# A change to a kernel

A Trainium2 kernel in raw Bass for eight cores. Each change is traced through the code before it is run; then its result is given, and at the end why.

## The inputs

From the reference program:

~~~python
D_MODEL = 1024
BATCH = 1
SEQ = 2048
DEPTH = 1
D_CONV = D_MODEL
CONV_WIDTH = 3
HEAD_DIM = 64
N_HEADS = D_MODEL // HEAD_DIM
N_KV_HEADS = 2
GROUP = N_HEADS // N_KV_HEADS
D_ATTN = N_HEADS * HEAD_DIM
D_KV = N_KV_HEADS * HEAD_DIM
WINDOW = 128
BLOCK = WINDOW
ROPE_THETA = 10000.0
RMS_EPS = 1e-6
SPLITS = (D_CONV, D_CONV, D_CONV, D_CONV, D_ATTN, D_KV, D_KV, D_ATTN, D_MODEL, D_MODEL)
D_IN = int(sum(SPLITS))
SPLIT_IDX = [int(s) for s in np.cumsum(SPLITS)[:-1]]
kernel_name = "hybrid_shortconv_swa_sink_gated_merge"
_drawn_inputs = setup_inputs
def setup_inputs(seed: int = 0) -> dict:
    key = jax.random.key(seed)
    ks = jax.random.split(key, 10)
    f32 = jnp.float32
    x = jax.random.normal(ks[0], (BATCH, SEQ, D_MODEL), f32)
    g_pre = 1.0 + 0.05 * jax.random.normal(ks[1], (DEPTH, D_MODEL), f32)
    g_post = 1.0 + 0.05 * jax.random.normal(ks[2], (DEPTH, D_MODEL), f32)
    w_in = jax.random.normal(ks[3], (DEPTH, D_MODEL, D_IN), f32) * D_MODEL ** -0.5
    w_conv = jax.random.normal(ks[4], (DEPTH, CONV_WIDTH, D_CONV), f32) * CONV_WIDTH ** -0.5
    sinks = 0.5 * jax.random.normal(ks[5], (DEPTH, N_HEADS), f32)
    w_proj_conv = jax.random.normal(ks[6], (DEPTH, D_CONV, D_MODEL), f32) * D_CONV ** -0.5
    w_proj_attn = jax.random.normal(ks[7], (DEPTH, D_ATTN, D_MODEL), f32) * D_ATTN ** -0.5
    w_out = jax.random.normal(ks[8], (DEPTH, D_MODEL, D_MODEL), f32) * D_MODEL ** -0.5
    return {"x": x, "g_pre": g_pre, "g_post": g_post, "w_in": w_in, "w_conv": w_conv,
            "sinks": sinks, "w_proj_conv": w_proj_conv, "w_proj_attn": w_proj_attn, "w_out": w_out}
def setup_inputs(seed=0):
    import zlib
    import numpy as np
    out = dict(_drawn_inputs(seed))
    spreads = {}
    factors = {'sinks': 8.0}
    for name, (base, spread) in spreads.items():
        noise = np.random.default_rng([zlib.crc32(name.encode()), seed]).standard_normal(out[name].shape)
        drawn = base * np.exp(spread * noise) if base else spread * noise
        out[name] = __import__('jax').numpy.asarray(drawn.astype(out[name].dtype))
    for name, factor in factors.items():
        out[name] = (out[name] * factor).astype(out[name].dtype)
    return out
~~~

## The kernel

This version passes the check below. Parts that the changes do not touch are left out, as marked.

~~~python
from contextlib import ExitStack
import numpy as np
import concourse.bass as bass
from concourse import mybir
F32 = mybir.dt.float32
F32R = mybir.dt.float32r
ACT = mybir.ActivationFunctionType
ALU = mybir.AluOpType
P = 128
CORES = 8
SEQ, D = 2048, 1024
KT = D // P
T = SEQ // CORES
TT = T // P
HALO = P
TILES = TT + 1
HEADS, HD, KVH = 16, 64, 2
UNIT_HEADS = 4
BLOCKS = TT
STEPS = HEADS // UNIT_HEADS * BLOCKS
EPS = 1e-6
MASKED = -1e30
TAPS = 3
HALF = 512
COLS = 1024
KV, Q, CONV, ZA, GATES, YAB, Y, UNITS = 0, 2, 10, 42, 50, 66, 82, 90
SLABS = KT // 2
Y_ORDER = [(0, 0), (0, 1), (1, 0), (1, 1), (0, 2), (0, 3), (1, 2), (1, 3)]
RAW_PAIRS = 3
BUFS = 5
AHEAD = 4
RING = 4
USE_KV, USE_Q = 0, TILES
USE_CONV = USE_Q + 2 * TT
USE_ZA = USE_CONV + 4 * KT
USE_GATES = USE_ZA + KT
USE_YAB = USE_GATES + 4 * TT
USE_MERGED = USE_YAB + 4 * TT
def scores_after(step):
    return CONV + 2 + 4 * step
def build(nc, x, weights, g_pre, g_post, w_conv, sinks, tables, masks, out):
    ctx = ExitStack()
    with ctx:
        def sbuf(name, shape, dtype=F32):
            return ctx.enter_context(nc.sbuf_tensor(name, shape, dtype))
        def sem(name):
            return ctx.enter_context(nc.semaphore(name))
        def f32(ap):
            return ap.bitcast(F32)
        w_raw = sbuf("w_raw", [P, RAW_PAIRS, 2, COLS])
        w_hi = sbuf("w_hi", [P, BUFS, COLS], F32R)
        w_lo = sbuf("w_lo", [P, BUFS, COLS], F32R)
        h_both = sbuf("h_both", [P, 2, KT, HALO + T], F32R)
        x_rows = sbuf("x_rows", [P, TT, D])
        qu = sbuf("qu", [P, HEADS, T], F32R)
        kk = sbuf("kk", [P, KVH, 2, HALO + T], F32R)
        vv = sbuf("vv", [P, TILES, KVH, 2 * HD], F32R)
        ua_hi = sbuf("ua_hi", [P, KT, T], F32R)
        ua_lo = sbuf("ua_lo", [P, KT, T], F32R)
        conv = sbuf("conv", [P, KT, T])
        zc = sbuf("zc", [P, KT, T])
        att = sbuf("att", [P, KT, T])
        gates = sbuf("gates", [P, 2, TT, D])
        prob = sbuf("prob", [P, 2, UNIT_HEADS, 2 * P])
        pt_hi = sbuf("pt_hi", [P, 2, UNIT_HEADS, P], F32R)
        pt_lo = sbuf("pt_lo", [P, 2, UNIT_HEADS, P], F32R)
        otmp = sbuf("otmp", [P, 2, P])
        conv_c = sbuf("conv_c", [P, 2, T + 2])
        conv_u = sbuf("conv_u", [P, T + 2])
        conv_y = sbuf("conv_y", [P, T])
        rope = sbuf("rope", [P, TILES, 2, HD])
        mask = sbuf("mask", [P, BLOCKS + 1, 2 * P])
        ident = sbuf("ident", [P, P])
        taps = sbuf("taps", [P, KT, TAPS])
        sink = sbuf("sink", [P, HEADS])
        rowmax = sbuf("rowmax", [P, 2, UNIT_HEADS])
        negmax = sbuf("negmax", [P, 2, UNIT_HEADS])
        sinkd = sbuf("sinkd", [P, 2, UNIT_HEADS])
        rowsum = sbuf("rowsum", [P, 2, UNIT_HEADS])
        denom = sbuf("denom", [P, 2, UNIT_HEADS])
        rden = sbuf("rden", [P, 2, UNIT_HEADS])
        x_mean = sbuf("x_mean", [P, TILES])
        x_rstd = sbuf("x_rstd", [P, TILES])
        y_mean = sbuf("y_mean", [P, 2, TT])
        y_left = sbuf("y_left", [P, TT])
        y_rstd = sbuf("y_rstd", [P, TT])
        eps = sbuf("eps", [P, 1])
        power = sbuf("power", [P, 1])
        gpre_cols = sbuf("gpre_cols", [P, KT])
        carrier = sbuf("carrier", [P, 1])
        flat_gates = gates[:, :, :, :].rearrange("p m t d -> p (m t) d")
        x_normed_rows = flat_gates[:, 0:TILES, :]
        za_sig, za_rows = (gates[:, 1, t, :].rearrange("p (a n) -> p a n", a=2) for t in (1, 0))
        gpre_wide = prob[:, 0, :, :].rearrange("p h k -> p (h k)").rearrange("p (c n) -> p c n", n=P)
        gpost = prob[:, 1, :, :].rearrange("p h k -> p (h k)")
        halo_rows = zc[:, 0:SLABS, :].rearrange("p a n -> p (a n)")
        y_rows = zc[:, :, :].rearrange("p (t a) n -> p t (a n)", t=TT)
        att_rows = att[:, :, :].rearrange("p (r a) n -> p r (a n)", a=2)
        conv_rows = conv[:, :, :].rearrange("p (r a) n -> p r (a n)", a=2)
        rotated_q = [att_rows[:, 0, :], att_rows[:, 1, :], conv_rows[:, 2, :], conv_rows[:, 3, :]]
        rotated_k, rotate_tmp = att_rows[:, 3, :], att_rows[:, 2, :]
        ub_hi, ub_lo = qu[:, 0:KT, :], qu[:, KT:2 * KT, :]
        h_lo, h_hi = h_both[:, 0, :, :], h_both[:, 1, :, :]
        m_hi, m_lo = h_hi[:, :, 0:T], h_lo[:, :, 0:T]
        pt_hi_flat, pt_lo_flat = (a[:, :, :, :].rearrange("p s h n -> p (s h n)") for a in (pt_hi, pt_lo))
        zeros = qu[:, 0:2, :]
        def input_rows(t):
            return halo_rows if t == 0 else x_rows[:, t - 1, :]
        ring_ps = ctx.enter_context(nc.psum_tensor("ring_ps", [P, RING, HALF], F32))
        side_ps = ctx.enter_context(nc.psum_tensor("side_ps", [P, 4, HALF], F32))
        s_ps = side_ps[:, 0:2, :].rearrange("p k n -> p (k n)").rearrange("p (h k) -> p h k", h=UNIT_HEADS)
        pt_flat, q_flat, o_flat = side_ps[:, 0:2, :].rearrange("p k n -> p (k n)"), side_ps[:, 2, :], side_ps[:, 3, :]
        pt_ps = pt_flat.rearrange("p (s h n) -> p s h n", s=2, h=UNIT_HEADS)
        q_ps = q_flat.rearrange("p (c n) -> p c n", n=P)
        o_ps = o_flat.rearrange("p (h n) -> p h n", h=UNIT_HEADS)
        k_ps = o_flat[:, 0:TILES * P].rearrange("p (t n) -> p t n", n=P)
        m_ps = [[q_ps, o_ps], [ring_ps[:, (USE_MERGED + t) % RING, :].rearrange("p (c n) -> p c n", n=P)
                               for t in range(TT)]]
        def rows_ps(t):
            first = 2 * (t % 2)
            return side_ps[:, first:first + 2, :].rearrange("p k n -> p (k n)").rearrange("p (c n) -> p c n", n=P)
        gpre = ring_ps[:, RING - 2:RING, :].rearrange("p k n -> p (k n)")
        def bank(use):
            return ring_ps[:, use % RING, :]
        def bank_parts(use):
            return bank(use).rearrange("p (a n) -> p n a", a=2)
        def y_bank(half, t):
            return side_ps[:, TT * half + t, :]
        x_loaded = [sem(f"x_loaded{t}") for t in range(TILES)]
        gpre_loaded = sem("gpre_loaded")
        ident_loaded = sem("ident_loaded")
        consts_loaded = sem("consts_loaded")
        gpost_loaded = sem("gpost_loaded")
        kv_loaded = [sem(f"kv_loaded{i}") for i in range(KV, Q)]
        w_loaded = [sem(f"w_loaded{i}") for i in range(RAW_PAIRS)]
        w_hi_ready = sem("w_hi_ready")
        w_lo_ready = sem("w_lo_ready")
        unit_done = sem("unit_done")
        bank_free = [sem(f"bank_free{i}") for i in range(RING)]
        zeros_set = sem("zeros_set")
        root_consts_set = sem("root_consts_set")
        gpre_widened = sem("gpre_widened")
        gpre_ready = sem("gpre_ready")
        x_mean_ready = sem("x_mean_ready")
        x_rstd_ready = sem("x_rstd_ready")
        x_normed = sem("x_normed")
        h_transposed = sem("h_transposed")
        h_hi_ready = sem("h_hi_ready")
        h_ready = sem("h_ready")
        kv_ready = sem("kv_ready")
        v_hi_ready = sem("v_hi_ready")
        rope_parts = sem("rope_parts")
        roped = sem("roped")
        k_transposed = sem("k_transposed")
        k_hi_ready = sem("k_hi_ready")
        k_ready = sem("k_ready")
        q_transposed = sem("q_transposed")
        q_hi_ready = sem("q_hi_ready")
        q_ready = sem("q_ready")
        scores_ready = sem("scores_ready")
        scores_used = sem("scores_used")
        negmax_ready = sem("negmax_ready")
        exp_done = sem("exp_done")
        denom_ready = sem("denom_ready")
        rden_ready = sem("rden_ready")
        probs_ready = sem("probs_ready")
        pt_transposed = sem("pt_transposed")
        pt_hi_ready = sem("pt_hi_ready")
        pt_lo_ready = sem("pt_lo_ready")
        o_ready = sem("o_ready")
        o_moved = sem("o_moved")
        o_added = sem("o_added")
        conv_c_ready = sem("conv_c_ready")
        tap_done = sem("tap_done")
        conv_bg_ready = sem("conv_bg_ready")
        conv_gated = sem("conv_gated")
        z_sig = sem("z_sig")
        ua_mixed = sem("ua_mixed")
        ua_hi_ready = sem("ua_hi_ready")
        ua_ready = sem("ua_ready")
        za_summed = sem("za_summed")
        za_sig_ready = sem("za_sig_ready")
        za_gate_ready = sem("za_gate_ready")
        ub_gated = sem("ub_gated")
        ub_hi_ready = sem("ub_hi_ready")
        ub_ready = sem("ub_ready")
        merged = sem("merged")
        m_transposed = sem("m_transposed")
        m_hi_ready = sem("m_hi_ready")
# ... lines 190 to 198 left out
        N_CONSTS = 4 * 16
        def token_cols(t):
            return slice(t * P, (t + 1) * P)
        def own_cols(t):
            return slice(HALO + t * P, HALO + (t + 1) * P)
        block = ctx.enter_context(nc.Block())
        @block.sync
        def _(sp):
            def load_pair(pair):
                sp.dma_start(w_raw[:, pair % RAW_PAIRS, :, :], weights[pair].rearrange("p (a n) -> p a n", a=2))\
                    .then_inc(w_loaded[pair % RAW_PAIRS], 16)
            def load_x(t):
                sp.dma_start(input_rows(t), x[t * P:(t + 1) * P, :]).then_inc(x_loaded[t], 16)
# ... lines 212 to 219 left out
            sp.dma_start(rope[:, :, :, :], tables.rearrange("p (t a d) -> p t a d", t=TILES, a=2))\
                .then_inc(consts_loaded, 16)
            sp.dma_start(mask[:, :, :], masks[:, P:].rearrange("p (b k) -> p b k", b=BLOCKS + 1))\
                .then_inc(consts_loaded, 16)
            sp.dma_start(taps[:, :, :], w_conv).then_inc(consts_loaded, 16)
# ... lines 225 to 231 left out
            for t in range(TT):
                for half in range(2):
                    cols = slice(half * HALF, (half + 1) * HALF)
                    sp.wait_ge(y_summed, 2 * t + half + 1)
                    sp.dma_start(out[t * P:(t + 1) * P, cols], y_rows[:, t, cols]).then_inc(out_stored, 16)
            sp.wait_ge(out_stored, TT * 2 * 16)
        @block.tensor
        def _(pe):
            def wait_weights(unit):
                pe.wait_ge(w_lo_ready, unit + 1)
            def parts(unit, k_tiles):
                return [w[:, unit % BUFS, :].rearrange("p (a n) -> p a n", a=k_tiles) for w in (w_hi, w_lo)]
            def wait_bank(use):
                if use >= RING:
                    pe.wait_ge(bank_free[use % RING], use // RING)
            def feature_unit(unit, dst, cols):
                wait_weights(unit)
                hi, lo = parts(unit, KT)
                for kt in range(KT):
                    for n, (w, moving) in enumerate(((lo, h_hi), (hi, h_lo), (hi, h_hi))):
                        ins = nc.tensor.matmul(dst, w[:, kt, :], moving[:, kt, cols],
                                               start=kt == 0 and n == 0, stop=kt == KT - 1 and n == 2)
                ins.then_inc(unit_done, 1)
            def wide_unit(unit, use):
                wait_weights(unit)
                wait_bank(use)
                hi, lo = parts(unit, KT)
                own = slice(HALO, HALO + T)
                for kt in range(KT):
                    both = (bank(use).rearrange("p (a n) -> p a n", a=2), hi[:, kt, :], h_both[:, :, kt, own])
                    small = (bank(use)[:, 0:T], lo[:, kt, :], h_hi[:, kt, own])
                    for n, (dst, w, moving) in enumerate((small, both) if kt else (both, small)):
                        ins = nc.tensor.matmul(dst, w, moving, start=kt == 0 and n == 0, stop=kt == KT - 1 and n == 1)
                ins.then_inc(unit_done, 1)
            def slab(unit, s, t, dst, a_hi, a_lo, cols):
                hi, lo = parts(unit, 2)
                for a in range(2):
                    kt = 2 * s + a
                    for n, (left, w) in enumerate(((a_lo, hi), (a_hi, lo), (a_hi, hi))):
                        ins = nc.tensor.matmul(dst, left[:, kt, cols], w[:, a, :],
                                               start=kt == 0 and n == 0, stop=kt == KT - 1 and n == 2)
                return ins
            def slab_unit(unit, s, use, a_hi, a_lo, cols_of):
                wait_weights(unit)
                for t in range(TT):
                    if s == 0:
                        wait_bank(use + t)
                    ins = slab(unit, s, t, bank(use + t), a_hi, a_lo, cols_of(t))
                ins.then_inc(unit_done, 1)
            def warm_up(count):
                for _ in range(count):
                    nc.tensor.matmul(bank(USE_KV), zeros[:, 0, 0:P], zeros.rearrange("p a n -> p (a n)"),
                                     start=True, stop=True)
            def spread_gain():
                pe.wait_ge(ident_loaded, 16)
                pe.wait_ge(gpre_widened, 1)
                for c in range(KT):
                    ins = nc.tensor.transpose(gpre[:, c * P:(c + 1) * P], gpre_wide[:, c, :], ident[:, :])
                ins.then_inc(gpre_ready, 1)
            def transpose_h(t, half):
                pe.wait_ge(x_normed, 2 * t + half + 1)
                if t >= 2:
                    pe.wait_ge(h_ready, 2 * (t - 2) + half + 1)
                for c in range(half * SLABS, (half + 1) * SLABS):
                    ins = nc.tensor.transpose(rows_ps(t)[:, c, :], x_normed_rows[:, t, c * P:(c + 1) * P], ident[:, :])
                ins.then_inc(h_transposed, 1)
            def kv_tile(t, unit):
                dst = bank(USE_KV + t)[:, 0:2 * KVH * HD]
                hi, lo = parts(unit, SLABS)
                if t == 0:
                    pe.wait_ge(w_hi_ready, unit + 1)
                for left, left_ready in ((h_hi, h_hi_ready), (h_lo, h_ready)):
                    pe.wait_ge(left_ready, 2 * t + unit + 1)
                    for a in range(SLABS):
                        kt = SLABS * unit + a
                        nc.tensor.matmul(dst, left[:, kt, token_cols(t)], hi[:, a, :],
                                         start=left is h_hi and kt == 0, stop=False)
                if t == 0:
                    wait_weights(unit)
                for a in range(SLABS):
                    kt = SLABS * unit + a
                    ins = nc.tensor.matmul(dst, h_hi[:, kt, token_cols(t)], lo[:, a, :],
                                           start=False, stop=kt == KT - 1)
                if unit == Q - 1:
                    ins.then_inc(kv_ready, 1)
                elif t == TILES - 1:
                    ins.then_inc(unit_done, 1)
            def transpose_k():
                pe.wait_ge(roped, TILES)
                for t in range(TILES):
                    ins = nc.tensor.transpose(k_ps[:, t, :], rotated_k[:, token_cols(t)], ident[:, :])
                ins.then_inc(k_transposed, 1)
            def transpose_q(n):
                pe.wait_ge(roped, TILES + n + 1)
                if n > 0:
                    pe.wait_ge(q_ready, n)
                for c in range(HALF // P):
                    ins = nc.tensor.transpose(q_ps[:, c, :], rotated_q[n][:, c * P:(c + 1) * P], ident[:, :])
                ins.then_inc(q_transposed, 1)
            def scores(u):
                g, b = divmod(u, BLOCKS)
                if u == 0:
                    pe.wait_ge(k_ready, 1)
                if u > 0:
                    pe.wait_ge(scores_used, u)
                if u > 1:
                    pe.wait_ge(pt_lo_ready, u - 1)
                pe.wait_ge(q_ready, TT * (g // 2) + b + 1)
                for head in range(UNIT_HEADS):
                    for part in (1, 0):
                        ins = nc.tensor.matmul(s_ps[:, head, :], qu[:, UNIT_HEADS * g + head, token_cols(b)],
                                               kk[:, g // 2, part, b * P:(b + 2) * P], start=part == 1, stop=part == 0)
                ins.then_inc(scores_ready, 1)
            def transpose_p(u):
                pe.wait_ge(probs_ready, u + 1)
                pe.wait_ge(scores_used, min(u + 2, STEPS))
                if u > 0:
                    pe.wait_ge(pt_lo_ready, u)
                for side in range(2):
                    for head in range(UNIT_HEADS):
                        ins = nc.tensor.transpose(pt_ps[:, side, head, :], prob[:, u % 2, head, side * P:(side + 1) * P],
                                                  ident[:, :])
                ins.then_inc(pt_transposed, 1)
            def values(u):
                g, b = divmod(u, BLOCKS)
                pe.wait_ge(pt_lo_ready, u + 1)
                if u == 0:
                    for t in range(TILES):
                        pe.wait_ge(bank_free[(USE_KV + t) % RING], 1)
                if u > 0:
                    pe.wait_ge(o_added, u)
                for n in range(4):
                    side, pt = n // 2, (pt_lo, pt_hi)[n % 2]
                    ins = nc.tensor.matmul(o_flat, vv[:, b + side, g // 2, :],
                                           pt[:, side, :, :].rearrange("p h n -> p (h n)"), start=n == 0, stop=n == 3)
                ins.then_inc(o_ready, 1)
            def attention(unit):
                for u in range(STEPS):
                    behind = unit - scores_after(u)
                    if behind == 7:
                        transpose_p(u)
                    if behind == 9:
                        values(u)
                    if behind == 0:
                        scores(u)
            def transpose_merged(half, t):
                pe.wait_ge(merged, TT * half + t + 1)
                if half == 0 and t == 0:
                    pe.wait_ge(q_ready, 2 * TT)
                if half == 0 and t == 1:
                    pe.wait_ge(o_added, STEPS)
                if half == 1:
                    wait_bank(USE_MERGED + t)
                for c in range(HALF // P):
                    ins = nc.tensor.transpose(m_ps[half][t][:, c, :],
                                              gates[:, 0, t, half * HALF + c * P:half * HALF + (c + 1) * P], ident[:, :])
                ins.then_inc(m_transposed, 1)
            pe.wait_ge(zeros_set, 1)
            warm_up(7)
            spread_gain()
            warm_up(3)
            for half in range(2):
                transpose_h(0, half)
            for t in range(TILES):
                kv_tile(t, 0)
                if t + 1 < TILES:
                    for half in range(2):
                        transpose_h(t + 1, half)
                kv_tile(t, 1)
            for unit in range(Q, CONV):
                half, s = divmod(unit - Q, SLABS)
                slab_unit(unit, s, USE_Q + TT * half, h_hi, h_lo, own_cols)
                if unit == Q + 2:
                    transpose_k()
                if unit >= CONV - TT:
                    transpose_q(unit - CONV + TT)
            for unit in range(CONV, ZA):
                c, which = divmod(unit - CONV, 4)
                use = USE_CONV + unit - CONV
                if which < 2:
                    wait_bank(use)
                    feature_unit(unit, bank(use)[:, 0:T + 2], slice(HALO - 2, HALO + T))
                else:
                    wide_unit(unit, use)
# ... lines 416 to 424 left out
            for unit in range(YAB, Y):
# ... lines 426 to 430 left out
                left = (ub_hi, ub_lo) if group % 2 else (ua_hi, ua_lo)
                slab_unit(unit, s, USE_YAB + TT * group, *left, token_cols)
                if unit in (YAB + 2 * SLABS + 1, YAB + 2 * SLABS + 2):
                    transpose_merged(0, unit - YAB - 2 * SLABS - 1)
            def output_slab(unit, t):
                half, s = Y_ORDER[unit - Y]
                return slab(unit, s, t, y_bank(half, t), m_hi, m_lo, token_cols(t))
            for unit in range(Y, UNITS - 2):
                half, s = Y_ORDER[unit - Y]
# ... lines 440 to 455 left out
        def _(act):
            def copy(dst, src):
                return nc.scalar.activation(dst, src, ACT.Copy)
            def weights_hi(unit):
                if unit >= UNITS:
                    return
                pair = unit // 2
                if pair == 0:
                    act.wait_ge(kv_loaded[unit], 16)
                else:
                    act.wait_ge(w_loaded[pair % RAW_PAIRS], 16 * (pair // RAW_PAIRS + (pair % RAW_PAIRS > 0)))
                wait_unit(unit - BUFS)
                copy(w_hi[:, unit % BUFS, :], w_raw[:, pair % RAW_PAIRS, unit % 2, :]).then_inc(w_hi_ready, 1)
            def wait_unit(unit):
                if unit < 0:
                    return
                if unit == Q - 1:
                    act.wait_ge(kv_ready, TILES)
                else:
                    act.wait_ge(unit_done, unit + 1 - (unit > Q - 1))
            def input_squares(t):
                act.wait_ge(x_loaded[t], 16)
                nc.scalar.activation(x_normed_rows[:, t, :], input_rows(t), ACT.Square, scale=D ** -0.5,
                                     accum_out=x_mean[:, t:t + 1]).then_inc(x_mean_ready, 1)
            def input_hi(t, half):
                act.wait_ge(h_transposed, 2 * t + half + 1)
                tiles = slice(half * SLABS, (half + 1) * SLABS)
                copy(h_hi[:, tiles, token_cols(t)], rows_ps(t)[:, tiles, :]).then_inc(h_hi_ready, 1)
            def v_hi(t):
                act.wait_ge(kv_ready, t + 1)
                copy(vv[:, t, :, 0:HD], bank(USE_KV + t)[:, KVH * HD:2 * KVH * HD].rearrange("p (g d) -> p g d", g=KVH))\
                    .then_inc(v_hi_ready, 1)
            def k_hi():
                act.wait_ge(k_transposed, 1)
                for g in range(KVH):
                    for half in range(2):
                        ins = copy(kk[HD * half:HD * (half + 1), g, 0, :].rearrange("p (t n) -> p t n", n=P),
                                   k_ps[HD * g:HD * (g + 1), :, :])
                ins.then_inc(k_hi_ready, 1)
            def q_hi(n):
                half, t = divmod(n, TT)
                act.wait_ge(q_transposed, n + 1)
                first = half * KT
                copy(qu[0:HD, first:first + KT:2, token_cols(t)], q_ps[0:HD, :, :])
                copy(qu[HD:P, first + 1:first + KT:2, token_cols(t)], q_ps[HD:P, :, :]).then_inc(q_hi_ready, 1)
            def exps(u):
                k = u % 2
                act.wait_ge(negmax_ready, u + 1)
                for head in range(UNIT_HEADS):
                    nc.scalar.activation(prob[:, k, head, :], prob[:, k, head, :], ACT.Exp,
                                         bias=negmax[:, k, head:head + 1], accum_out=rowsum[:, k, head:head + 1])
                nc.scalar.activation(sinkd[:, k, :], sinkd[:, k, :], ACT.Exp).then_inc(exp_done, 1)
            def normalise(u):
                k = u % 2
                act.wait_ge(rden_ready, u + 1)
                for head in range(UNIT_HEADS):
                    ins = nc.scalar.activation(prob[:, k, head, :], prob[:, k, head, :], ACT.Copy,
                                               scale=rden[:, k, head:head + 1])
                ins.then_inc(probs_ready, 1)
            def probs_hi(u):
                act.wait_ge(pt_transposed, u + 1)
                if u > 0:
                    act.wait_ge(o_ready, u)
                copy(pt_hi_flat, pt_flat).then_inc(pt_hi_ready, 1)
            def move_o(u):
                act.wait_ge(o_ready, u + 1)
                if u > 0:
                    act.wait_ge(o_added, u)
                copy(otmp[0:HD, :, :], o_ps[HD:P, 0:UNIT_HEADS:2, :])
                copy(otmp[HD:P, :, :], o_ps[0:HD, 1:UNIT_HEADS:2, :]).then_inc(o_moved, 1)
            def conv_evacuate(unit):
                c, which = divmod(unit - CONV, 4)
                use = USE_CONV + unit - CONV
                if which == 0:
                    wait_unit(unit)
                    if c >= 2:
                        act.wait_ge(tap_done, TAPS * (c - 1))
                    copy(conv_c[:, c % 2, :], bank(use)[:, 0:T + 2]).then_inc(bank_free[use % RING], 1)
            def za_sigmoid(pair):
                act.wait_ge(za_summed, 2 * pair + 2)
                if pair >= 2:
                    act.wait_ge(ub_gated, pair - 1)
                nc.scalar.activation(za_sig[:, pair % 2, :], za_rows[:, pair % 2, :], ACT.Sigmoid)\
                    .then_inc(za_sig_ready, 1)
            def attention_hi(pair):
                act.wait_ge(ub_gated, pair + 1)
                copy(ub_hi[:, 2 * pair:2 * pair + 2, :], att[:, 2 * pair:2 * pair + 2, :]).then_inc(ub_hi_ready, 1)
            def z_sigmoid(pair):
                act.wait_ge(conv_gated, 2 * pair + 2)
                nc.scalar.activation(zc[:, 2 * pair:2 * pair + 2, :], zc[:, 2 * pair:2 * pair + 2, :], ACT.Sigmoid)\
                    .then_inc(z_sig, 1)
            def conv_hi(pair):
                act.wait_ge(ua_mixed, pair + 1)
                copy(ua_hi[:, 2 * pair:2 * pair + 2, :], conv[:, 2 * pair:2 * pair + 2, :]).then_inc(ua_hi_ready, 1)
            def gate_sigmoids(group):
                half, m = divmod(group, 2)
                wait_unit(GATES + SLABS * (group + 1) - 1)
                if group == 1:
                    act.wait_ge(ub_gated, SLABS)
                for t in range(TT):
                    use = USE_GATES + TT * group + t
                    nc.scalar.activation(gates[:, m, t, half * HALF:(half + 1) * HALF], bank(use), ACT.Sigmoid)\
                        .then_inc(bank_free[use % RING], 1)
            def merged_hi(half, t):
                act.wait_ge(m_transposed, TT * half + t + 1)
                copy(m_hi[:, half * SLABS:(half + 1) * SLABS, token_cols(t)], m_ps[half][t]).then_inc(m_hi_ready, 1)
            def y_square(half, t):
                n = TT * half + t
                act.wait_ge(y_ready, n + 1)
                nc.scalar.activation(conv_rows[:, n, :], y_bank(half, t), ACT.Square, scale=D ** -0.5,
                                     accum_out=y_mean[:, half, t:t + 1]).then_inc(y_mean_ready, 1)
# ... lines 567 to 624 left out
        def _(dve):
            def mult(dst, a, b):
                return nc.vector.tensor_tensor(dst, a, b, ALU.mult)
            def minus(dst, a, b):
                return nc.vector.tensor_tensor(dst, a, b, ALU.subtract)
            def weights_lo(unit):
                if unit >= UNITS:
                    return
                dve.wait_ge(w_hi_ready, unit + 1)
                minus(w_lo[:, unit % BUFS, :], w_raw[:, unit // 2 % RAW_PAIRS, unit % 2, :],
                      f32(w_hi[:, unit % BUFS, :])).then_inc(w_lo_ready, 1)
            def wait_unit(unit):
                dve.wait_ge(unit_done, unit + 1 - (unit > Q - 1))
            def input_norm(t):
                dve.wait_ge(x_rstd_ready, t + 1)
                for half in range(2):
                    cols = slice(half * HALF, (half + 1) * HALF)
                    nc.vector.scalar_tensor_tensor(x_normed_rows[:, t, cols], input_rows(t)[:, cols],
                                                   x_rstd[:, t:t + 1], gpre[:, cols], ALU.mult, ALU.mult)\
                        .then_inc(x_normed, 1)
            def input_lo(t, half):
                dve.wait_ge(h_hi_ready, 2 * t + half + 1)
                tiles = slice(half * SLABS, (half + 1) * SLABS)
                minus(h_lo[:, tiles, token_cols(t)], rows_ps(t)[:, tiles, :], f32(h_hi[:, tiles, token_cols(t)]))\
                    .then_inc(h_ready, 1)
            def rotate(src, heads, t, dst, tmp, release):
                dst, tmp = (a.rearrange("p (h d) -> p h d", h=heads) for a in (dst, tmp))
                low, high = slice(0, HD // 2), slice(HD // 2, HD)
                def table(which, dims):
                    return rope[:, t, which, dims].unsqueeze(1).broadcast_to([P, heads, dims.stop - dims.start])
                mult(dst, src, table(0, slice(0, HD)))
                mult(tmp[:, :, low], src[:, :, high], table(1, low))
                mult(tmp[:, :, high], src[:, :, low], table(1, high)).then_inc(release, 1)
                return dst, tmp
            def k_and_v(t):
                dve.wait_ge(v_hi_ready, t + 1)
                both = bank(USE_KV + t)[:, 0:2 * KVH * HD].rearrange("p (m g d) -> p m g d", m=2, g=KVH)
                dst, tmp = rotate(both[:, 0, :, :], KVH, t, rotated_k[:, token_cols(t)], rotate_tmp[:, token_cols(t)],
                                  rope_parts)
                dve.wait_ge(rope_parts, t + 1)
                nc.vector.tensor_add(dst, dst, tmp).then_inc(roped, 1)
                minus(vv[:, t, :, HD:2 * HD], both[:, 1, :, :], f32(vv[:, t, :, 0:HD]))\
                    .then_inc(bank_free[(USE_KV + t) % RING], 1)
            def rotate_q(n):
                half, t = divmod(n, TT)
                use = USE_Q + n
                wait_unit(Q + SLABS * (half + 1) - 1)
                dve.wait_ge(roped, TILES + n)
                dst, tmp = rotate(bank(use).rearrange("p (h d) -> p h d", d=HD), HEADS // 2, 1 + t,
                                  rotated_q[n], rotate_tmp, bank_free[use % RING])
                dve.wait_ge(bank_free[use % RING], use // RING + 1)
                nc.vector.tensor_add(dst, dst, tmp).then_inc(roped, 1)
            def k_lo():
                dve.wait_ge(k_hi_ready, 1)
                for g in range(KVH):
                    own = slice(HD * g, HD * (g + 1))
                    for half in range(2):
                        ins = minus(kk[HD * half:HD * (half + 1), g, 1, :].rearrange("p (t n) -> p t n", n=P),
                                    k_ps[own, :, :], f32(kk[own, g, 0, :]).rearrange("p (t n) -> p t n", n=P))
                ins.then_inc(k_ready, 1)
            def q_lo(n):
                half, t = divmod(n, TT)
                dve.wait_ge(q_hi_ready, n + 1)
                even, odd = slice(half * KT, half * KT + KT, 2), slice(half * KT + 1, half * KT + KT, 2)
                minus(qu[HD:P, even, token_cols(t)], q_ps[0:HD, :, :], f32(qu[0:HD, even, token_cols(t)]))
                minus(qu[0:HD, odd, token_cols(t)], q_ps[HD:P, :, :], f32(qu[HD:P, odd, token_cols(t)]))\
                    .then_inc(q_ready, 1)
            def scale_scores(u):
                k, (g, b) = u % 2, divmod(u, BLOCKS)
                dve.wait_ge(scores_ready, u + 1)
                if u >= 2:
                    dve.wait_ge(pt_transposed, u - 1)
                nc.vector.memset(carrier[:, :], 0.0)
                for head in range(UNIT_HEADS):
                    n = UNIT_HEADS * g + head
                    ins = nc.vector.tensor_tensor_reduce(
                        out=prob[:, k, head, :], in0=s_ps[:, head, :], in1=mask[:, b, :],
                        scale=HD ** -0.5, scalar=sink[:, n:n + 1], op0=ALU.add, op1=ALU.max,
                        accum_out=rowmax[:, k, head:head + 1])
                ins.then_inc(scores_used, 1)
                dve.wait_ge(scores_used, u + 1)
                minus(sinkd[:, k, :], sink[:, UNIT_HEADS * g:UNIT_HEADS * (g + 1)], rowmax[:, k, :])
                nc.vector.tensor_scalar(negmax[:, k, :], rowmax[:, k, :], -1.0, None, ALU.mult).then_inc(negmax_ready, 1)
            def denominators(u):
                k = u % 2
                dve.wait_ge(exp_done, u + 1)
                nc.vector.tensor_add(denom[:, k, :], rowsum[:, k, :], sinkd[:, k, :]).then_inc(denom_ready, 1)
                dve.wait_ge(denom_ready, u + 1)
                nc.vector.reciprocal(rden[:, k, :], denom[:, k, :]).then_inc(rden_ready, 1)
            def probs_lo(u):
                dve.wait_ge(pt_hi_ready, u + 1)
                minus(pt_lo_flat, pt_flat, f32(pt_hi_flat)).then_inc(pt_lo_ready, 1)
            def add_o(u):
                g, b = divmod(u, BLOCKS)
                dve.wait_ge(o_moved, u + 1)
                tiles, cols = slice(2 * g, 2 * g + 2), token_cols(b)
                nc.vector.tensor_add(att[0:HD, tiles, cols], o_ps[0:HD, 0:UNIT_HEADS:2, :], otmp[0:HD, :, :])
                nc.vector.tensor_add(att[HD:P, tiles, cols], o_ps[HD:P, 1:UNIT_HEADS:2, :], otmp[HD:P, :, :])\
                    .then_inc(o_added, 1)
            def sum_parts(dst, use):
                return nc.vector.tensor_reduce(dst, bank_parts(use), mybir.AxisListType.X, ALU.add)
            def conv_step(unit):
                c, which = divmod(unit - CONV, 4)
                use = USE_CONV + unit - CONV
                free = bank_free[use % RING]
                if which == 1:
                    dve.wait_ge(bank_free[(use - 1) % RING], (use - 1) // RING + 1)
                    wait_unit(unit)
                    mult(conv_u[:, :], bank(use)[:, 0:T + 2], conv_c[:, c % 2, :]).then_inc(free, 1)
                    dve.wait_ge(free, use // RING + 1)
                    nc.vector.tensor_scalar(conv_y[:, :], conv_u[:, 0:T], taps[:, c, 0:1], None, ALU.mult)\
                        .then_inc(tap_done, 1)
                    for tap in range(1, TAPS):
                        dve.wait_ge(tap_done, TAPS * c + tap)
                        nc.vector.scalar_tensor_tensor(conv_y[:, :], conv_u[:, tap:tap + T], taps[:, c, tap:tap + 1],
                                                       conv_y[:, :], ALU.mult, ALU.add).then_inc(tap_done, 1)
                if which == 2:
                    wait_unit(unit)
                    sum_parts(conv[:, c, :], use).then_inc(free, 1)
                    dve.wait_ge(free, use // RING + 1)
                    dve.wait_ge(tap_done, TAPS * (c + 1))
                    mult(conv[:, c, :], conv[:, c, :], conv_y[:, :]).then_inc(conv_bg_ready, 1)
                if which == 3:
                    wait_unit(unit)
                    sum_parts(zc[:, c, :], use).then_inc(free, 1)
                    dve.wait_ge(free, use // RING + 1)
                    dve.wait_ge(conv_bg_ready, c + 1)
                    mult(conv[:, c, :], conv[:, c, :], zc[:, c, :]).then_inc(conv_gated, 1)
            def conv_mix(pair):
                tiles = slice(2 * pair, 2 * pair + 2)
                dve.wait_ge(z_sig, pair + 1)
                mult(conv[:, tiles, :], conv[:, tiles, :], zc[:, tiles, :]).then_inc(ua_mixed, 1)
            def conv_lo(pair):
                tiles = slice(2 * pair, 2 * pair + 2)
                dve.wait_ge(ua_hi_ready, pair + 1)
                minus(ua_lo[:, tiles, :], conv[:, tiles, :], f32(ua_hi[:, tiles, :])).then_inc(ua_ready, 1)
            def za_sum(unit):
                pair, k = divmod(unit - ZA, 2)
                use = USE_ZA + unit - ZA
                wait_unit(unit)
                if pair >= 2:
                    dve.wait_ge(za_gate_ready, pair - 1)
                sum_parts(za_rows[:, pair % 2, k * T:(k + 1) * T], use)\
                    .then_inc(bank_free[use % RING], 1)
                dve.wait_ge(bank_free[use % RING], use // RING + 1).then_inc(za_summed, 1)
            def attention_gate(pair):
                tiles = slice(2 * pair, 2 * pair + 2)
                dve.wait_ge(za_sig_ready, pair + 1)
                silu = za_sig[:, pair % 2, :]
                mult(silu, za_rows[:, pair % 2, :], silu).then_inc(za_gate_ready, 1)
                dve.wait_ge(za_gate_ready, pair + 1)
                dve.wait_ge(o_added, BLOCKS * (pair + 1))
                mult(att[:, tiles, :], att[:, tiles, :], silu.rearrange("p (a n) -> p a n", a=2)).then_inc(ub_gated, 1)
            def attention_lo(pair):
                tiles = slice(2 * pair, 2 * pair + 2)
                dve.wait_ge(ub_hi_ready, pair + 1)
                minus(ub_lo[:, tiles, :], att[:, tiles, :], f32(ub_hi[:, tiles, :])).then_inc(ub_ready, 1)
            def merge(group):
                half, m = divmod(group, 2)
                cols = slice(half * HALF, (half + 1) * HALF)
                wait_unit(YAB + SLABS * (group + 1) - 1)
                for t in range(TT):
# ... lines 787 to 795 left out
            def merged_lo(half, t):
                tiles = slice(half * SLABS, (half + 1) * SLABS)
                dve.wait_ge(m_hi_ready, TT * half + t + 1)
                minus(m_lo[:, tiles, token_cols(t)], m_ps[half][t], f32(m_hi[:, tiles, token_cols(t)]))\
                    .then_inc(m_ready, 1)
            def y_gain(half, t):
                cols = slice(half * HALF, (half + 1) * HALF)
                dve.wait_ge(y_mean_ready, TT * half + t + 1)
                mult(y_rows[:, t, cols], y_bank(half, t), gpost[:, cols]).then_inc(y_gained, 1)
            def y_finish(t, half):
                cols = slice(half * HALF, (half + 1) * HALF)
                dve.wait_ge(y_rstd_ready, t + 1)
                dve.wait_ge(y_gained, TT * half + t + 1)
                nc.vector.scalar_tensor_tensor(y_rows[:, t, cols], y_rows[:, t, cols], y_rstd[:, t:t + 1],
                                               x_rows[:, t, cols], ALU.mult, ALU.add).then_inc(y_summed, 1)
# ... lines 811 to 876 left out
        def _(pool):
            def inverse_root(count, dst, mean, rest, ready):
                nc.gpsimd.tensor_tensor(dst, mean, rest, ALU.add).then_inc(squares_summed, 1)
                pool.wait_ge(squares_summed, count)
                nc.gpsimd.tensor_tensor(dst, dst, power[:, :], ALU.pow).then_inc(ready, 1)
            def output_left(t):
                col = slice(t, t + 1)
                pool.wait_ge(y_mean_ready, t + 1)
                nc.gpsimd.tensor_tensor(y_left[:, col], y_mean[:, 0, col], eps[:, :], ALU.add)\
                    .then_inc(y_left_ready, 1)
# ... lines 887 to 898 left out
def weight_units(w_in, w_proj_conv, w_proj_attn, w_out):
    widths = (D, D, D, D, D, KVH * HD, KVH * HD, D, D, D)
    ends = np.cumsum(widths)
    xc, bg, cg, zc, q, k, v, za, ga, gb = (w_in[:, e - w:e] for e, w in zip(ends, widths))
    def tiles(w, k_tiles):
        return w.reshape(KT // k_tiles, k_tiles, P, w.shape[1]).transpose(0, 2, 1, 3).reshape(KT // k_tiles, P, COLS)
    def halves(*ws):
        return [tiles(w[:, half * HALF:(half + 1) * HALF], 2) for half in range(2) for w in ws]
    units = [tiles(np.concatenate([k, v], axis=1), SLABS)] + halves(q)
    for c in range(KT):
# ... lines 909 to 913 left out
    units = np.concatenate(units)
    return np.ascontiguousarray(units.reshape(UNITS // 2, 2, P, COLS).transpose(0, 2, 1, 3)
                                .reshape(UNITS // 2, P, 2 * COLS))
def rope_tables(core):
    inv = (10000.0 ** (-np.arange(0, HD, 2, dtype=np.float32) / np.float32(HD))).astype(np.float32)
    positions = np.arange(core * T - HALO, (core + 1) * T).astype(np.float32)
    angle = (positions[:, None] * inv[None, :]).astype(np.float32).astype(np.float64)
    cos, sin = np.cos(angle), np.sin(angle)
    both = np.concatenate([cos, cos, -sin, sin], axis=1).astype(np.float32)
    return np.ascontiguousarray(both.reshape(TILES, P, 2 * 2 * HD // 2).transpose(1, 0, 2).reshape(P, -1))
def mask_table(core):
    qi, kj = np.arange(P)[:, None], np.arange(P)[None, :]
    previous = np.where(kj > qi, 0.0, MASKED)
    own = np.where(kj <= qi, 0.0, MASKED)
    first = np.full((P, P), MASKED) if core == 0 else previous
    sides = (previous.T == 0, own.T == 0)
    return np.concatenate([np.eye(P), first, own, previous, own, *sides], axis=1).astype(np.float32)
def kernel(x, g_pre, g_post, w_in, w_conv, sinks, w_proj_conv, w_proj_attn, w_out):
    import concourse.bacc as bacc
# ... lines 933 to 941 left out
    per_core = [{"x": np.ascontiguousarray(rows[core * T:core * T + HALO + T]), **shared,
                 "tables": rope_tables(core), "masks": mask_table(core)} for core in range(CORES)]
    nc = bacc.Bacc("TRN2", target_bir_lowering=False, num_devices=CORES)
    args = [nc.dram_tensor(name, a.shape, F32, kind="ExternalInput").ap() for name, a in per_core[0].items()]
    out = nc.dram_tensor("out", (T, D), F32, kind="ExternalOutput").ap()
    build(nc, *args, out)
    result = run_bass_kernel_spmd(nc, per_core, core_ids=list(range(CORES)))
    return np.concatenate([result.results[core]["out"] for core in range(CORES)]).reshape(1, SEQ, D)
~~~

## The check

Each version is built for the chip and then run in the instruction-level simulator with its race detector on. The run must end, and the outputs must be finite and agree with the reference within bounds. A version can fail by a data race, a semaphore race, a deadlock, NaN or inf, wrong values, a read of memory that it has not written, or a refusal by the build. The simulator fills memory that was never written with NaN and refuses most reads of bytes that still belong to an earlier tile.

## Change 1, to the kernel above

~~~diff
--- before.py
+++ after.py
@@ -116,6 +116,8 @@
         k_ps = o_flat[:, 0:TILES * P].rearrange("p (t n) -> p t n", n=P)
         m_ps = [[q_ps, o_ps], [ring_ps[:, (USE_MERGED + t) % RING, :].rearrange("p (c n) -> p c n", n=P)
                                for t in range(TT)]]
+        def s_of(head):
+            return s_ps[:, 2 * (head % 2) + head // 2, :]
         def rows_ps(t):
             first = 2 * (t % 2)
             return side_ps[:, first:first + 2, :].rearrange("p k n -> p (k n)").rearrange("p (c n) -> p c n", n=P)
@@ -337,10 +339,14 @@
                 if u > 1:
                     pe.wait_ge(pt_lo_ready, u - 1)
                 pe.wait_ge(q_ready, TT * (g // 2) + b + 1)
+                keys = slice(b * P, (b + 2) * P)
                 for head in range(UNIT_HEADS):
-                    for part in (1, 0):
-                        ins = nc.tensor.matmul(s_ps[:, head, :], qu[:, UNIT_HEADS * g + head, token_cols(b)],
-                                               kk[:, g // 2, part, b * P:(b + 2) * P], start=part == 1, stop=part == 0)
+                    high = slice(HD * (head % 2), HD * (head % 2) + HD)
+                    nc.tensor.matmul(s_of(head), qu[high, UNIT_HEADS * g + head, token_cols(b)],
+                                     kk[high, g // 2, 1, keys], start=head < 2, stop=False, skip_group_check=True)
+                for head in range(UNIT_HEADS):
+                    ins = nc.tensor.matmul(s_of(head), qu[:, UNIT_HEADS * g + head, token_cols(b)],
+                                           kk[:, g // 2, 0, keys], start=False, stop=True, skip_group_check=True)
                 ins.then_inc(scores_ready, 1)
             def transpose_p(u):
                 pe.wait_ge(probs_ready, u + 1)
@@ -698,7 +704,7 @@
                 for head in range(UNIT_HEADS):
                     n = UNIT_HEADS * g + head
                     ins = nc.vector.tensor_tensor_reduce(
-                        out=prob[:, k, head, :], in0=s_ps[:, head, :], in1=mask[:, b, :],
+                        out=prob[:, k, head, :], in0=s_of(head), in1=mask[:, b, :],
                         scale=HD ** -0.5, scalar=sink[:, n:n + 1], op0=ALU.add, op1=ALU.max,
                         accum_out=rowmax[:, k, head:head + 1])
                 ins.then_inc(scores_used, 1)
~~~

### Trace

1. The diff, hunk by hunk.
- Hunk 1 adds `s_of(head)`, a view of `s_ps` at slot `2 * (head % 2) + head // 2`. `s_ps` covers banks 0 and 1 of `side_ps`. No storage is added.
- Hunk 2, in `scores(u)`, splits the per-head pair of matmuls into two loops. The first multiplies with `kk` part 1 on 64 partitions chosen by `high`, with `start=head < 2`. The second multiplies with part 0 on 128 partitions, with `start=False, stop=True`. All eight carry `skip_group_check=True`. The increment of `scores_ready` stays on the last instruction.
- Hunk 3, in `scale_scores(u)`, reads `in0=s_of(head)` instead of `s_ps[:, head, :]`.

2. Slots and banks. `s_ps` is 1024 fp32 seen as four heads of 256, so slots 0 and 1 fill bank 0 (512 fp32, 2048 bytes) and slots 2 and 3 fill bank 1. The formula gives head 0 slot 0, head 1 slot 2, head 2 slot 1, head 3 slot 3. This is a permutation, with even heads in bank 0 and odd heads in bank 1. Each output is 256 fp32 wide and stays inside one bank. The reader uses the same function, and `prob`, `rowmax` and `sink` keep the real head index. The other views of these banks are `rows_ps`, finished before attention, `pt_ps`, written by transposes, and `y_bank` for half 0, written in the later output units. None assumes a head order inside the scores.

3. Does `high` pick the partitions that hold the high part of q? `q_hi` writes `qu[0:HD, first:first + KT:2, ...]` for even head indices and `qu[HD:P, first + 1:first + KT:2, ...]` for odd ones. `q_lo` writes the opposite halves. In `scores`, the index into `qu` is `UNIT_HEADS * g + head`; since `UNIT_HEADS` is 4, its parity is that of `head`. For u = 0 (g = 0, b = 0), head 1 takes partitions 64..127 of `qu[..., 1, ...]`, the high part. For u = 4 (g = 2, b = 0), head 2 is index 10, even, partitions 0..63, high. For u = 7 (g = 3, b = 1), head 3 is index 15, odd, partitions 64..127, high. The selection is right on every trip.

4. What the sum now holds. `k_hi` copies the high part of k into both halves of `kk[:, g, 0, :]`, and `k_lo` writes `kk[HD * half:HD * (half + 1), g, 1, :]` for both halves, so part 1 holds the low part twice. Before, the sum was (q_hi + q_lo)·k_lo + (q_hi + q_lo)·k_hi. Now the first loop gives q_hi·k_lo and the second gives q_hi·k_hi + q_lo·k_hi. Only q_lo·k_lo is gone, a product of two rounding residues. The kernel's other split products, such as `((a_lo, hi), (a_hi, lo), (a_hi, hi))`, also leave that term out, and its size is the square of the float32r rounding error. The scores do not move visibly, even with sinks multiplied by 8, because the sink enters separately.

5. Accumulation bits, bank 0. Order: head 0 part 1 with start, head 2 part 1 without, head 0 part 0, head 2 part 0. The Trainium skill's PSUM page states that a starting matmul clears the written bits of the whole 2 KiB bank over the quadrants it writes, and that a later matmul overwrites where the bit is clear. M is 128, so all four quadrants are cleared. Head 0 sets the bits of columns 0..255. Head 2 finds columns 256..511 clear, whatever `transpose_p` left there, and overwrites. Both part 0 matmuls then add.

6. Could a second start wipe a partial sum? `start=head < 2` is true for heads 0 and 1 only. Head 1's slot is 2, in bank 1, so its clear misses bank 0. Bank 1 runs head 1 with start, head 3 onto clear bits, then two additions. With the old slots, heads 0 and 1 would have shared bank 0 and head 1's start would have cleared head 0's bits; the new mapping is what prevents that. Both groups use disjoint columns, as that page requires.

7. Row tiles. A K = 64 operand at partitions 0 lands in rows 0..63, one at partition 64 in rows 64..127. The PSUM page warns that different row tiles writing one bank × quadrant at once collide. The first loop writes (rows 0..63, bank 0), (rows 64..127, bank 1), then the same pair again. Two different row tiles never share a bank here; heads 0 and 2 use the same row tile.

8. Do the full-height matmuls collide with the small ones? After head 3 (upper rows, bank 1) comes head 0 part 0, which needs all 128 rows and writes bank 0, where the last writer was head 2 in rows 0..63. It streams through those same rows, and the tensor engine page states that matmuls start and complete in program order. Head 1 part 0, in bank 1, has that full matmul between it and head 3. No concurrent pair of distinct row tiles on one bank follows from this order.

9. Operand legality. `qu[high, ...]` and `kk[high, ...]` start at the same partition, 0 or 64, both permitted row positions. The stationary operand is 64×128, the moving one 64×256, both float32r as before; the output is fp32 at partition 0. `skip_group_check` is a builder argument that the printed lines use nowhere else. Head 2 and head 3 are groups opened without their own start; nothing printed contradicts the flag's acceptance.

10. Waits. For u = 0: `k_ready` 1 and `q_ready` 1. For u = 3: `scores_used` 3, `pt_lo_ready` 2, `q_ready` 2. For u = 7: `scores_used` 7, `pt_lo_ready` 6, `q_ready` 4. All precede the first new matmul and are unchanged. The new reads are subsets of the old ones, so `k_ready` and `q_ready` cover them.

11. Release of the banks. `scores_ready` now sits on head 3 part 0, the last of eight matmuls, and in-order completion makes it cover all. Vector waits `scores_ready` at u + 1 before reading any slot, so it cannot read bank 0 while head 2 is still being written. `scores_used` follows its fourth read, and `transpose_p(u)` still waits `scores_used` at min(u + 2, 8). Semaphore counts are the same, so neither a cycle nor an ambiguous wait is introduced.

12. Forecast. The riskiest new access is head 2's and head 3's unstarted write onto columns left by earlier transposes; `start=head < 2` together with the parity slots of `s_of` closes it. The remaining doubt is the builder's treatment of 64-row float32r operands and of the skipped group check. The expected result is a pass.

Verdict before the run: it passes the check (chance of passing: 86 in 100).

### Result

The version passed the check. It also gave the right result on a Trainium2 chip.

## Why change 1 passed

A near version failed with a data race:

~~~text
PsumBankConflict: PSUM bank conflict (core 0): PE WRITE(side_ps) and the earlier PE WRITE(side_ps) both use PSUM bank 5, partitions 0-31, and nothing orders them: the earlier instruction is PE instruction #291 and engine PE is only synchronized with PE instructions through #221. PSUM collision: two Tensor Engine matmuls from different row tiles (stationary operands at SBUF partitions 64 and 0, tiling mode 64x128) write the same PSUM bank quadrant (partitions 0-127 and 0-127) without ordering. The PE array runs different row tiles of one tiling mode concurrently; on trn2 this is NRT error 1004 (PSUM_COLLISION) at 4 or more fp32 columns per matmul and silently wrong sums at 1-2 columns.
[cut]
~~~

From that version to this one:

~~~diff
--- before.py
+++ after.py
@@ -117,4 +117,6 @@
         m_ps = [[q_ps, o_ps], [ring_ps[:, (USE_MERGED + t) % RING, :].rearrange("p (c n) -> p c n", n=P)
                                for t in range(TT)]]
+        def s_of(head):
+            return s_ps[:, 2 * (head % 2) + head // 2, :]
         def rows_ps(t):
             first = 2 * (t % 2)
@@ -339,10 +341,10 @@
                 pe.wait_ge(q_ready, TT * (g // 2) + b + 1)
                 keys = slice(b * P, (b + 2) * P)
-                for head in (0, 3, 2, 1):
+                for head in range(UNIT_HEADS):
                     high = slice(HD * (head % 2), HD * (head % 2) + HD)
-                    nc.tensor.matmul(s_ps[:, head, :], qu[high, UNIT_HEADS * g + head, token_cols(b)],
-                                     kk[high, g // 2, 1, keys], start=head % 3 == 0, stop=False, skip_group_check=True)
+                    nc.tensor.matmul(s_of(head), qu[high, UNIT_HEADS * g + head, token_cols(b)],
+                                     kk[high, g // 2, 1, keys], start=head < 2, stop=False, skip_group_check=True)
                 for head in range(UNIT_HEADS):
-                    ins = nc.tensor.matmul(s_ps[:, head, :], qu[:, UNIT_HEADS * g + head, token_cols(b)],
+                    ins = nc.tensor.matmul(s_of(head), qu[:, UNIT_HEADS * g + head, token_cols(b)],
                                            kk[:, g // 2, 0, keys], start=False, stop=True, skip_group_check=True)
                 ins.then_inc(scores_ready, 1)
@@ -703,5 +705,5 @@
                     n = UNIT_HEADS * g + head
                     ins = nc.vector.tensor_tensor_reduce(
-                        out=prob[:, k, head, :], in0=s_ps[:, head, :], in1=mask[:, b, :],
+                        out=prob[:, k, head, :], in0=s_of(head), in1=mask[:, b, :],
                         scale=HD ** -0.5, scalar=sink[:, n:n + 1], op0=ALU.add, op1=ALU.max,
                         accum_out=rowmax[:, k, head:head + 1])
~~~

The easiest place to break was the first loop of `scores`, where four 64-row matmuls alternate between two row tiles: `high` is partitions 0..63 for even heads and 64..127 for odd heads. By the PSUM page, different row tiles may not write one bank at the same time, and the chip does not arbitrate.

The line that keeps it right is `return s_ps[:, 2 * (head % 2) + head // 2, :]`. It puts heads 0 and 2 in the first bank of `side_ps` and heads 1 and 3 in the second, so each bank receives one row tile in that loop. `start=head < 2` then clears each bank once, and heads 2 and 3 write the bank's other 256 columns onto clear bits.

The near version kept `s_ps[:, head, :]` with the order `(0, 3, 2, 1)`. Heads 2 and 3 shared the second bank from opposite row tiles, and so did heads 0 and 1 in the first. Its message reports two PE writes to bank 5 with stationary operands at partitions 64 and 0. If `side_ps` follows the four-bank `ring_ps`, bank 5 is its second bank, and the likely pair is head 3 and then head 2.

The trace in hindsight. The forecast was right. Steps 6 and 7 decided it: parity slots give one `start` per bank and one row tile per bank in the first loop. One sentence of step 4 is too wide: not every other split product leaves out the low-by-low term, because `values` multiplies both `pt_lo` and `pt_hi` by `vv`, which holds the high and the low part of v, and `add_o` adds both halves. The step's conclusion about the scores does not depend on it. 

The pass settles the doubts of steps 9 and 12: the 64-row float32r operands and `skip_group_check=True` were accepted. The chip run also supports step 8, whose full-height matmuls gave the right result after the small ones; its argument from program order alone is weak, because the message reports a conflict between two PE writes despite that order. The message names 64x128 tiles of one tiling mode.

Step 2's placing of attention among the units rests partly on left-out lines, since no printed line calls `attention`.

To carry over. When a matmul is narrowed to part of the partitions, list the row tile, tiling mode and PSUM bank quadrant of each write: different row tiles of one tiling mode must not write one bank quadrant without ordering, and a bank quadrant shared by accumulation groups that are open at once takes a `start` only on the first matmul there.
